# A change to a kernel

A Trainium2 kernel in raw Bass. Each change is traced through the code before it is run; then its result is given, and at the end why.

## The inputs

From the reference program:

~~~python
D_MODEL = 1024
BATCH = 1
SEQ = 1024
DEPTH = 1
CONV_WIDTH = D_MODEL // 2
CONV_K = 3
N_HEADS = 4
HEAD_DIM = D_MODEL // 16
V_DIM = 2 * HEAD_DIM
ATTN_WIDTH = N_HEADS * V_DIM
N_BRANCH = 2
D_FF = 4 * D_MODEL
Q_BLOCK = 128
EPS = 1e-6
IN_WIDTH = 3 * CONV_WIDTH + 3 * ATTN_WIDTH + N_BRANCH * D_MODEL
kernel_name = "hybrid_shortconv_diffattn_alibi_encoder"
_drawn_inputs = setup_inputs
def setup_inputs(seed: int = 0) -> dict:
    key = jax.random.key(seed)
    ks = jax.random.split(key, 12)
    f32 = jnp.float32
    n = lambda k, shp: jax.random.normal(k, shp, dtype=f32)
    return {
        "x": n(ks[0], (BATCH, SEQ, D_MODEL)),
        "w_in": n(ks[1], (DEPTH, D_MODEL, IN_WIDTH)) * D_MODEL ** -0.5,
        "b_gate": 0.01 * n(ks[2], (DEPTH, N_BRANCH, D_MODEL)),
        "conv_w": n(ks[3], (DEPTH, CONV_K, CONV_WIDTH)) * CONV_K ** -0.5,
        "w_conv_out": n(ks[4], (DEPTH, CONV_WIDTH, D_MODEL)) * CONV_WIDTH ** -0.5,
        "lambda_qk": 0.1 * n(ks[5], (DEPTH, 4, HEAD_DIM)),
        "subln_g": 1.0 + 0.02 * n(ks[6], (DEPTH, V_DIM)),
        "w_attn_out": n(ks[7], (DEPTH, ATTN_WIDTH, D_MODEL)) * ATTN_WIDTH ** -0.5,
        "w_o": n(ks[8], (DEPTH, D_MODEL, D_MODEL)) * D_MODEL ** -0.5,
        "norm_g": 1.0 + 0.02 * n(ks[9], (DEPTH, 4, D_MODEL)),
        "w_ff1": n(ks[10], (DEPTH, D_MODEL, D_FF)) * D_MODEL ** -0.5,
        "w_ff2": n(ks[11], (DEPTH, D_FF, D_MODEL)) * D_FF ** -0.5,
    }
def setup_inputs(seed=0):
    import zlib
    import numpy as np
    out = dict(_drawn_inputs(seed))
    spreads = {}
    factors = {'b_gate': 8.0, 'subln_g': 5.575}
    for name, (base, spread) in spreads.items():
        noise = np.random.default_rng([zlib.crc32(name.encode()), seed]).standard_normal(out[name].shape)
        drawn = base * np.exp(spread * noise) if base else spread * noise
        out[name] = __import__('jax').numpy.asarray(drawn.astype(out[name].dtype))
    for name, factor in factors.items():
        out[name] = (out[name] * factor).astype(out[name].dtype)
    return out
~~~

## The kernel

This version passes the check below. Parts that the changes do not touch are left out, as marked.

~~~python
from contextlib import ExitStack
import concourse.bass as bass
from concourse import mybir
ALU = mybir.AluOpType
ACT = mybir.ActivationFunctionType
F32 = mybir.dt.float32
F32R = mybir.dt.float32r
P = 128
D = 1024
S = 1024
KT = D // P
TT = S // P
HALF = 512
NH = S // HALF
CONV_K = 3
CT = D // 2 // P
HEADS = 4
HD = D // 16
QB = S // P
FF = 4 * D
FFC = 4
# ... lines 22 to 24 left out
SCALE = HD ** -0.5
SLOPES = [2.0 ** (-8.0 * (h + 1) / HEADS) for h in range(HEADS)]
RING = 2
PAR_G = 0
PAR_B = PAR_G + 4 * KT
PAR_C = PAR_B + 2 * KT
PAR_S = PAR_C + CONV_K * CT
NPAR = PAR_S + 1
COL_H, COL_B, COL_C = 0, CT * P, 2 * CT * P
COL_Q = 3 * CT * P
# ... lines 35 to 59 stand in the diff
          w_ff1, w_ff2, out):
    ctx = ExitStack()
    def sb(name, shape, dt=F32, scope=None):
        return (scope or ctx).enter_context(nc.sbuf_tensor(name, shape, dt))
    def sem(name):
        return ctx.enter_context(nc.semaphore(name))
    with ctx:
        act_hl = [sb("act_hi", [P, KT, S], F32R), sb("act_lo", [P, KT, S], F32R)]
        w_raw = [sb(f"w_raw{s}", [P, KT, P]) for s in range(RING)]
        w_hl = [[sb(f"w_hi{s}", [P, KT, P], F32R), sb(f"w_lo{s}", [P, KT, P], F32R)] for s in range(RING)]
# ... lines 70 to 79 stand in the diff
        weight2, eps, spare, maxima = small[:, 6:7], small[:, 7:8], small[:, 8:9], small[:, 10:12]
        dots, dot_exp, lam_diff = small[:, 12:14], small[:, 14:16], small[:, 16:17]
        with ExitStack() as scope:
            z = sb("z", [P, CT, S], scope=scope)
            o = sb("o", [P, HEADS, S], scope=scope)
            with ExitStack() as loop_scope:
                table = sb("alibi", [P, 2 * S - P], scope=loop_scope)
# ... lines 87 to 111 stand in the diff
        acc = sb("acc", [P, KT, S])
# ... lines 113 to 119 stand in the diff
        ost = [sb(f"ost{s}", [P, D]) for s in range(2)]
        psum = ctx.enter_context(nc.psum_tensor("psum", [P, 8, HALF], F32))
        SB, TBK = 2, 6
        gates = nc.dram_tensor("gates_scratch", [2, KT, P, S], F32, kind="Internal").ap()
        x_landed = [sem(f"x_landed{t}") for t in range(TT)]
        par_landed = sem("par_landed")
        setup = sem("setup")
        vec_setup = sem("vector_setup")
        par_t = sem("par_transposed")
# ... lines 129 to 135 stand in the diff
        xt_done = sem("x_transposed")
        u_hi = sem("u_hi")
        u_ready = sem("u_ready")
        w_landed = [sem(f"w_landed{s}") for s in range(RING)]
        w_hi = sem("w_hi_ready")
        w_split = sem("w_split")
        proj_done = sem("proj_done")
        qk_hi = sem("qk_hi")
        qk_ready = sem("qk_ready")
# ... lines 145 to 148 left out
        z_ready = sem("z_ready")
        bias_ready = sem("gate_bias_ready")
        gate_ready = sem("gate_ready")
        gate_stored = [sem(f"gate_stored{s}") for s in range(2)]
        tb_done = sem("tb_done")
        tb_hi = sem("tb_hi")
        tb_free = sem("tb_free")
        s_done = sem("scores_done")
        s_read = sem("scores_read")
        table_ready = sem("alibi_scaled")
        max_ready = sem("max_ready")
        exp_done = sem("exp_done")
        combine = sem("combine_steps")
        a_ready = sem("a_ready")
# ... lines 163 to 171 stand in the diff
        gate_landed = [sem(f"gate_landed{s}") for s in range(2)]
        br_done = sem("branches_done")
# ... lines 174 to 202 left out
        stored = [sem(f"stored{s}") for s in range(2)]
        x_tiles = x.rearrange("b (t p) d -> p (b t) d", p=P)
# ... lines 205 to 219 stand in the diff
                eng.wait_ge(semaphore, value)
# ... lines 221 to 259 stand in the diff
            sp.wait_ge(br_done, 4 * KT)
            for t in range(TT):
                sp.dma_start(x2[:, t], x_tiles[:, t]).then_inc(x2_landed, 16)
            with sp.Fori(0, CHUNKS) as i:
                for j in range(FFC):
                    load(i * FF_PANELS + (P_FF + j), j % RING,
                         (w_raw[j % RING][:], w1_t[:, :, bass.ds(i * (FFC * P) + j * P, P)]))
                for j in range(KT // 2):
                    slot = (FFC + j) % RING
# ... lines 269 to 277 left out
        def _(pool):
# ... lines 279 to 290 left out
            with pool.Fori(0, KT) as i:
                for h in range(NH):
                    pool.wait_ge(msq_ready, i * NH + (h + 1))
                    pool.wait_ge(msq_added, i * NH + (h + NH - 1))
                    nc.gpsimd.tensor_tensor(ssq[h][:], ssq[h][:], fsq[h][:], ALU.add).then_inc(msq_added, 1)
# ... lines 296 to 298 left out
        def _(pe):
            pe.sem_inc(m_ready, 2)
            pe.sem_inc(f_ready, 2)
            def product(bank, stat, moving, kts):
                terms = [(kt, a, b) for kt in kts for a, b in PASSES]
                for t, (kt, a, b) in enumerate(terms):
                    mm = nc.tensor.matmul(bank, stat(a, kt), moving(b, kt), start=(t == 0),
# ... lines 306 to 333 stand in the diff
                            pe.wait_ge(qk_ready, i * 4 + (3 + h))
                        elif kind == "h":
                            pe.wait_ge(vt_ready, i * 2 + (1 + h))
                        elif kind == "c":
# ... lines 338 to 361 stand in the diff
                            pe.wait_ge(vt_ready, i * 2 + 2)
                        else:
                            pe.wait_ge(a_ready, i * QB + (n + 1 if n < 7 else 0))
                        wait(pe, tb_free, tb_use(i, kind, n))
                        src = vt if kind == "VT" else e[0]
                        for k in range(TT):
                            mm = nc.tensor.transpose(psum[:, TBK + k // 4, (k % 4) * P:(k % 4 + 1) * P],
                                                     src[:, k * P:(k + 1) * P], ident[:])
                        mm.then_inc(tb_done, 1)
                    elif kind == "AV":
# ... lines 372 to 393 stand in the diff
                    for h in range(NH):
                        for br in range(2):
                            pe.wait_ge(br_read, i * (4 * RING) + (4 * j + 2 * h + br + 1))
                            src = (z_hl, o_hl)[br]
                            product(psum[:, 2 * h + br], lambda a, kt: w_hl[j][a][:, CT * br + kt],
                                    lambda b, kt: src[b][:, kt, half_cols[h]], range(CT)).then_inc(br_done, 1)
            pe.wait_ge(br_read, 4 * KT + 4)
            pe.wait_ge(merged_ready, NH * KT)
            with pe.Fori(0, KT // RING) as i:
                for j in range(RING):
                    pe.wait_ge(w_split, i * RING + (P_WO + j + 1))
# ... lines 405 to 460 left out
            for t in range(TT):
                if t % 4 == 0:
                    pe.wait_ge(y_ready, KT * (t // 4 + 1))
                wait(pe, ost_ready[t % 2], 2 * (t // 2))
                for kt in range(KT):
                    mm = nc.tensor.transpose(psum[:, 2 * (t % 2) + kt // 4, (kt % 4) * P:(kt % 4 + 1) * P],
                                             m[:, kt, t * P:(t + 1) * P], ident[:])
# ... lines 468 to 473 stand in the diff
            def squares(n, src):
                wait(act, sq_summed, n - 1)
                nc.scalar.activation(fsq[n % 2][:], src, ACT.Square).then_inc(sq_ready, 1)
            act.wait_ge(dots_ready, 2)
# ... lines 478 to 511 stand in the diff
                                                 ).then_inc(h_ready, 1)
# ... lines 513 to 527 stand in the diff
                            nc.scalar.activation(e[c][:], e[c][:], ACT.Exp, scale=SCALE, bias=neg_max[:, c:c + 1],
                                                 accum_out=exp_sum[:, c:c + 1]).then_inc(exp_done, 1)
                    elif kind in ("VT", "T"):
# ... lines 531 to 561 stand in the diff
                    split_hi(i * RING + (P_BR + j + 1), (j + 1) % RING, i + (P_BR + j + 1) // RING)
            with act.Fori(0, KT // RING) as i:
                for j in range(RING):
                    for h in range(NH):
# ... lines 566 to 568 left out
                        nc.scalar.activation(fsq[h][:], psum[:, h], ACT.Square).then_inc(msq_ready, 1)
# ... lines 570 to 623 left out
        def _(dve):
            vec = nc.vector
            def lo_part(dst_hl, idx, src, semaphore, gain=None):
                hi, lo = dst_hl[0][idx].bitcast(F32), dst_hl[1][idx]
                if gain is None:
                    return vec.tensor_tensor(lo, src, hi, ALU.subtract).then_inc(semaphore, 1)
                return vec.scalar_tensor_tensor(out=lo, in0=src, scalar=gain, in1=hi, op0=ALU.mult,
                                                op1=ALU.subtract).then_inc(semaphore, 1)
            def split_lo(panel, slot):
                dve.wait_ge(w_hi, panel + 1)
                vec.tensor_tensor(w_hl[slot][1][:], w_raw[slot][:], w_hl[slot][0][:].bitcast(F32), ALU.subtract
                                  ).then_inc(w_split, 1)
            vec.memset(eps, EPS).then_inc(vec_setup, 1)
            dve.wait_ge(par_landed, 16 * 5)
            for c in range(2):
                wait(dve, dots_ready, c)
                vec.tensor_tensor_reduce(out=lq_junk[:], in0=lqk[:, 2 * c], in1=lqk[:, 2 * c + 1], scale=1.0,
                                         scalar=0.0, op0=ALU.mult, op1=ALU.add, accum_out=dots[:, c:c + 1]
                                         ).then_inc(dots_ready, 1)
# ... lines 643 to 655 stand in the diff
                dve.wait_ge(row_rstd, h + 1)
# ... lines 657 to 691 stand in the diff
                                    if tap == 0:
                                        dve.wait_ge(c_ready, i * 2 + 2)
                                        vec.tensor_scalar(one(z, i), win, wc, None, ALU.mult).then_inc(taps, 1)
                                    else:
                                        dve.wait_ge(taps, i * CONV_K + tap)
# ... lines 697 to 708 stand in the diff
                                              ).then_inc(table_ready, 1)
                        if n == 0:
                            dve.wait_ge(table_ready, i + 1)
                        dve.wait_ge(s_done, i * QB + (n + 1))
                        vec.memset(spare, 0.0)
                        start = S - P - P * n
                        for c in range(2):
                            ins = vec.tensor_tensor_reduce(
                                out=e[c][:], in0=psum[:, SB + 2 * c:SB + 2 * c + 2].rearrange("p b c -> p (b c)"),
                                in1=table[:, start:start + S], scale=1.0, scalar=-3.0e38, op0=ALU.add, op1=ALU.max,
                                accum_out=maxima[:, c:c + 1])
# ... lines 720 to 722 left out
                    elif kind == "C":
# ... lines 724 to 727 left out
                        vec.tensor_scalar(weight2, recip[:, 1:2], neg_lam, None, ALU.mult).then_inc(combine, 1)
                        dve.wait_ge(combine, blk * 3 + 2)
                        vec.tensor_scalar(e[1][:], e[1][:], weight2, None, ALU.mult).then_inc(combine, 1)
                        dve.wait_ge(combine, blk * 3 + 3)
                        vec.scalar_tensor_tensor(out=e[0][:], in0=e[0][:], scalar=recip[:, 0:1], in1=e[1][:],
                                                 op0=ALU.mult, op1=ALU.add).then_inc(a_ready, 1)
                    elif kind in ("VT", "T"):
                        dve.wait_ge(tb_hi, i * (QB + 1) + {"VT": 1, "T": 2 + n if n < 7 else 0}[kind])
                        if kind == "VT":
                            lo_part(v_hl, slice(None), tb_tiles, tb_free)
                        else:
# ... lines 739 to 763 stand in the diff
                        n = NH * j + h
                        for br in range(2):
# ... lines 766 to 768 left out
                            vec.scalar_tensor_tensor(out=prod[br][:], in0=gate_in[h][:, br], scalar=1.0,
                                                     in1=psum[:, 2 * h + br], op0=ALU.add, op1=ALU.mult
# ... lines 771 to 873 left out
~~~

## The check

Each version is built for the chip and then run in the instruction-level simulator with its race detector on. The run must end, and the outputs must be finite and agree with the reference within bounds. A version can fail by a data race, a semaphore race, a deadlock, NaN or inf, wrong values, a read of memory that it has not written, or a refusal by the build. The simulator fills memory that was never written with NaN and refuses most reads of bytes that still belong to an earlier tile.

## Change 1, to the kernel above

~~~diff
--- before.py
+++ after.py
@@ -35,25 +35,35 @@
 COL_K = COL_Q + HEADS * P
 COL_V = COL_K + HEADS * P
 COL_G = COL_V + HEADS * P
-OPENING = [("q", 0), ("q", 1), ("k", 0), ("k", 1)]
-OPENING_WITH_TAIL = [("q", 0), ("C", 7), ("q", 1), ("T", 7), ("k", 0), ("AV", 1), ("k", 1)]
-REST = [("v", 0), ("v", 1), ("S", 0), ("M", 0), ("h", 0), ("C", 0), ("VT", 0), ("S", 1), ("h", 1), ("T", 0),
-        ("M", 1), ("c", 0), ("C", 1), ("S", 2), ("c", 1), ("T", 1), ("M", 2), ("b", 0), ("C", 2), ("S", 3),
-        ("b", 1), ("T", 2), ("M", 3), ("g", 0), ("C", 3), ("S", 4), ("g", 1), ("T", 3), ("M", 4), ("g", 2),
-        ("AV", 0), ("C", 4), ("S", 5), ("g", 3), ("T", 4), ("M", 5), ("g", 4), ("C", 5), ("S", 6), ("g", 5),
-        ("T", 5), ("M", 6), ("g", 6), ("C", 6), ("S", 7), ("g", 7), ("T", 6), ("M", 7)]
-TAIL = [("C", 7), ("T", 7), ("AV", 1)]
+TURN = [("q", 0), ("C", 7), ("q", 1), ("T", 7), ("k", 0), ("AV", 1), ("k", 1), ("v", 0), ("O", 1), ("v", 1),
+        ("S", 0), ("h", 0), ("VT", 0), ("M", 0), ("h", 1), ("C", 0), ("S", 1), ("c", 0), ("T", 0), ("M", 1),
+        ("c", 1), ("C", 1), ("S", 2), ("b", 0), ("T", 1), ("M", 2), ("b", 1), ("C", 2), ("S", 3), ("g", 0),
+        ("T", 2), ("M", 3), ("g", 1), ("C", 3), ("S", 4), ("T", 3), ("M", 4), ("g", 2), ("C", 4), ("AV", 0), ("S", 5),
+        ("T", 4), ("M", 5), ("g", 3), ("C", 5), ("O", 0), ("S", 6), ("T", 5), ("M", 6), ("C", 6), ("S", 7), ("T", 6),
+        ("M", 7)]
+FROM_LAST_HEAD = [("C", 7), ("T", 7), ("AV", 1), ("O", 1)]
+FIRST_TURN = [x for x in TURN if x not in FROM_LAST_HEAD]
+AFTER = [[("g", 0), ("C", 7), ("g", 1), ("T", 7), ("g", 2), ("AV", 1), ("ZS", 0), ("ZS", 1), ("g", 3), ("O", 1)],
+         [("ZS", 2), ("ZS", 3), ("g", 0), ("OS", 0), ("OS", 1), ("g", 1), ("OS", 2), ("OS", 3), ("g", 2), ("g", 3)]]
 PANELS = ["q", "k", "v", "h", "c", "b", "g"]
-HEAD_PANELS = 10
+GATE_PANELS = 2
+HEAD_PANELS = len(PANELS) - 1 + GATE_PANELS
 HEAD_UNITS = 2 * HEAD_PANELS
-TB_USES = 11
-TB = {("VT", 0): 0, ("AV", 0): 5, ("AV", 1): 10}
-TB.update({("T", t): 1 + t + (t > 3) for t in range(QB)})
+GATE_TURNS = 2 * KT // GATE_PANELS
+TB = {x: n for n, x in enumerate([x for x in FIRST_TURN if x[0] in ("VT", "T", "AV", "O")]
+                                 + [x for x in FROM_LAST_HEAD if x[0] != "C"])}
+TB_USES = len(TB)
 PASSES = ((0, 0), (0, 1), (1, 0))
-def unit_of(kind, n):
-    return 2 * PANELS.index(kind) + n
+def unit_of(i, kind, n, after=False):
+    if after:
+        return i * (2 * GATE_PANELS) + (2 * HEADS * (len(PANELS) - 1) + n)
+    return i * HEAD_UNITS + (2 * PANELS.index(kind) + n)
+def panel_of(i, kind, n, after=False, ahead=0):
+    per, first = (GATE_PANELS, HEADS * (len(PANELS) - 1)) if after else (HEAD_PANELS, PANELS.index(kind))
+    j = first + n // 2 + ahead
+    return i * per + j, j % RING, i * (per // RING) + j // RING
 def tb_use(i, kind, n):
-    return i * TB_USES + (TB[kind, n] - (TB_USES if (kind, n) in (("T", 7), ("AV", 1)) else 0))
+    return (i - ((kind, n) in FROM_LAST_HEAD)) * TB_USES + TB[kind, n]
 def one(ap, i):
     return ap[:, bass.ds(i, 1)].rearrange("p o c -> p (o c)")
 def build(nc, x, w_in, b_gate, conv_w, w_conv_out, lambda_qk, subln_g, w_attn_out, w_o, norm_g,
@@ -70,10 +80,11 @@
         ident = sb("ident", [P, P])
         ones = sb("ones", [P, P])
         par = sb("par", [P, NPAR + 2])
-        bhalf = sb("bhalf", [P, 2 * KT])
-        gate_bias = sb("gate_bias", [P, 4])
+        gate_bias = sb("gate_bias", [P, GATE_PANELS])
         stats = sb("stats", [P, 2 * TT])
         small = sb("small", [P, 20])
+        staging = [sb(f"staging{s}", [P, HALF]) for s in range(2)]
+        dev = sb("dev", [P, HALF])
         neg_lam = par[:, NPAR:NPAR + 1]
         sub_gain = par[:, NPAR + 1:NPAR + 2]
         neg_max, exp_sum, recip = small[:, 0:2], small[:, 2:4], small[:, 4:6]
@@ -87,25 +98,23 @@
                 inner = sb("inner", [P, S + 2], scope=loop_scope)
                 with ExitStack() as s1:
                     xn = sb("xn", [P, TT, D], scope=s1)
-                    xsq = sb("xsq", [P, D], scope=s1)
+                    xsq = [sb(f"xsq{s}", [P, D], scope=s1) for s in range(2)]
                     par_rows = sb("par_rows", [NPAR, P], scope=s1)
                     lqk = sb("lqk", [P, 4, HD], scope=s1)
                     lq_junk = sb("lq_junk", [P, HD], scope=s1)
                 with ExitStack() as s2:
-                    q_hl = [sb("q_hi", [P, S], F32R, s2), sb("q_lo", [P, S], F32R, s2)]
-                    k_hl = [sb("k_hi", [P, S], F32R, s2), sb("k_lo", [P, S], F32R, s2)]
-                    vt = sb("vt", [P, S], scope=s2)
+                    q_st = [sb(f"q_stack{c}", [P, S], F32R, s2) for c in range(2)]
+                    k_st = [sb(f"k_stack{c}", [P, S], F32R, s2) for c in range(2)]
+                    k_lo = sb("k_lo", [P, S], F32R, s2)
                     v_hl = [sb("v_hi", [P, TT, P], F32R, s2), sb("v_lo", [P, TT, P], F32R, s2)]
                     e = [sb(f"e{c}", [P, S], scope=s2) for c in range(2)]
+                    vt = e[1]
                     at_hl = [sb("at_hi", [P, TT, HALF], F32R, s2), sb("at_lo", [P, TT, HALF], F32R, s2)]
-                    gate_out = [sb(f"gate_out{s}", [P, HALF], scope=s2) for s in range(2)]
             with ExitStack() as s3:
                 z_hl = [sb("z_hi", [P, CT, S], F32R, s3), sb("z_lo", [P, CT, S], F32R, s3)]
                 o_hl = [sb("o_hi", [P, HEADS, S], F32R, s3), sb("o_lo", [P, HEADS, S], F32R, s3)]
                 gate_in = [sb(f"gate_in{s}", [P, 2, HALF], scope=s3) for s in range(2)]
                 prod = [sb(f"prod{s}", [P, HALF], scope=s3) for s in range(3)]
-                osq = [sb(f"osq{s}", [P, HALF], scope=s3) for s in range(2)]
-                odev = sb("odev", [P, HALF], scope=s3)
         m = sb("m", [P, KT, S])
         with ExitStack() as s4:
             x2 = sb("x2", [P, TT, D], scope=s4)
@@ -113,7 +122,6 @@
         relu = [sb(f"relu{s}", [P, HALF]) for s in range(2)]
         fsq = [sb(f"fsq{s}", [P, HALF]) for s in range(2)]
         ssq = [sb(f"ssq{s}", [P, HALF]) for s in range(2)]
-        dev = sb("dev", [P, HALF])
         rstd = sb("rstd", [P, HALF])
         with ExitStack() as s5:
             f_hl = [sb("f_hi", [P, FFC, S], F32R, s5), sb("f_lo", [P, FFC, S], F32R, s5)]
@@ -129,7 +137,7 @@
         par_ready = sem("par_ready")
         dots_ready = sem("lambda_dots_ready")
         dot_exp_ready = sem("lambda_exp_ready")
-        row_sums = sem("row_sums")
+        row_sums = [sem(f"row_sums{s}") for s in range(2)]
         row_dev = sem("row_deviations")
         row_rstd = sem("row_rstd")
         xn_ready = sem("x_normed")
@@ -163,9 +171,7 @@
         zhi_ready = sem("z_hi_ready")
         zlo_ready = sem("z_lo_ready")
         osq_ready = sem("o_squares_ready")
-        osum_done = sem("o_sums_done")
         odev_ready = sem("o_deviations_ready")
-        orstd_ready = sem("o_rstd_ready")
         o_scaled = sem("o_scaled")
         ohi_ready = sem("o_hi_ready")
         olo_ready = sem("o_lo_ready")
@@ -205,15 +211,17 @@
         out_tiles = out.rearrange("b (t p) d -> p (b t) d", p=P)
         w_in_t, w_co_t, w_ao_t, w_o_t, w1_t, w2_t = (
             w.rearrange("l (k p) n -> p (l k) n", p=P) for w in (w_in, w_conv_out, w_attn_out, w_o, w_ff1, w_ff2))
-        P_BR = HEADS * HEAD_PANELS
+        P_BR = HEADS * (len(PANELS) - 1) + 2 * KT
         P_WO = P_BR + KT
         P_FF = P_WO + KT
         FF_PANELS = FFC + KT // 2
         P_END = P_FF + CHUNKS * FF_PANELS
-        O_UNITS = HEADS * NH
+        GATE_UNITS = 2 * GATE_PANELS
         FF1_UNITS, FF2_UNITS = NH * FFC, NH * KT
         FF_UNITS = FF1_UNITS + FF2_UNITS
         tb_tiles = psum[:, TBK:TBK + 2].rearrange("p b (k c) -> p (b k) c", c=P)
+        own = [slice(c * HD, (c + 1) * HD) for c in range(2)]
+        other = [own[1], own[0]]
         half_cols = [slice(h * HALF, (h + 1) * HALF) for h in range(NH)]
         def wait(eng, semaphore, value):
             if not isinstance(value, int) or value > 0:
@@ -221,39 +229,44 @@
         block = ctx.enter_context(nc.Block())
         @block.sync
         def _(sp):
-            for t in range(TT):
-                sp.dma_start(xn[:, t], x_tiles[:, t]).then_inc(x_landed[t], 16)
-                if t == 0:
-                    for src, a, b in ((norm_g, PAR_G, PAR_B), (b_gate, PAR_B, PAR_C), (conv_w, PAR_C, PAR_S)):
-                        sp.dma_start(par_rows[a:b, :], src.rearrange("l n (k c) -> (l n k) c", c=P)
-                                     ).then_inc(par_landed, 16)
-                    sp.dma_start(par_rows[PAR_S:NPAR, :], subln_g).then_inc(par_landed, 16)
-                    sp.dma_start(lqk[:].rearrange("p n c -> p (n c)"),
-                                 lambda_qk.rearrange("l n c -> l (n c)").to_broadcast([P, 4 * HD])
-                                 ).then_inc(par_landed, 16)
             def load(panel, slot, *pairs):
                 wait(sp, w_split, panel - (RING - 1))
                 for dst, src in pairs:
                     sp.dma_start(dst, src).then_inc(w_landed[slot], 32 // len(pairs))
-            def head_panels(i):
-                columns = [(COL_Q, 1), (COL_K, 1), (COL_V, 1), (COL_H, 1), (COL_C, 1), (COL_B, 1)]
-                columns += [(COL_G + g * P, 4) for g in range(4)]
-                for j, (col, stride) in enumerate(columns):
-                    load(i * HEAD_PANELS + j, j % RING,
-                         (w_raw[j % RING][:], w_in_t.rearrange("p k (b c) -> p k b c", c=P)
-                          [:, :, bass.ds(i * stride + col // P, 1)].rearrange("p k b c -> p k (b c)")))
-            head_panels(0)
+            def w_in_panel(panel, slot, column):
+                load(panel, slot, (w_raw[slot][:], w_in_t.rearrange("p k (b c) -> p k b c", c=P)
+                                   [:, :, bass.ds(column, 1)].rearrange("p k b c -> p k (b c)")))
+            def head_panels(i, js):
+                columns = [i + col // P for col in (COL_Q, COL_K, COL_V, COL_H, COL_C, COL_B)]
+                columns += [i * GATE_PANELS + (COL_G // P + g) for g in range(GATE_PANELS)]
+                for j in js:
+                    w_in_panel(i * HEAD_PANELS + j, j % RING, columns[j])
+            for h in range(NH):
+                for t in range(h * TT // NH, (h + 1) * TT // NH):
+                    sp.dma_start(xn[:, t], x_tiles[:, t]).then_inc(x_landed[t], 16)
+                head_panels(0, [h])
+            head_panels(0, range(NH, HEAD_PANELS))
             with sp.Fori(1, HEADS) as i:
-                head_panels(i)
-            with sp.Fori(0, KT // RING) as i:
+                head_panels(i, range(HEAD_PANELS))
+            with sp.Fori(HEADS, GATE_TURNS) as i:
+                for g in range(GATE_PANELS):
+                    w_in_panel(i * GATE_PANELS + (P_BR - 2 * KT + g), g % RING, i * GATE_PANELS + (COL_G // P + g))
+            def branch_panels(i):
                 for j in range(RING):
                     cols = bass.ds(i * (RING * P) + j * P, P)
                     load(i * RING + (P_BR + j), j, (w_raw[j][:, 0:CT], w_co_t[:, :, cols]),
                          (w_raw[j][:, CT:KT], w_ao_t[:, :, cols]))
                     for h in range(NH):
+                        if isinstance(i, int):
+                            sp.wait_ge(gate_stored[h], 16 * (KT + i * RING + j + 1))
                         sp.wait_ge(br_read, i * (4 * RING) + 4 * j + 2 * h + 2)
                         sp.dma_start(gate_in[h][:], gates[:, bass.ds(i * RING + j, 1), :, half_cols[h]]
                                      .rearrange("b o p c -> p (b o) c")).then_inc(gate_landed[h], 16)
+            branch_panels(0)
+            for h in range(NH):
+                sp.wait_ge(gate_stored[h], 16 * 2 * KT)
+            with sp.Fori(1, KT // RING) as i:
+                branch_panels(i)
             with sp.Fori(0, KT // RING) as i:
                 for j in range(RING):
                     load(i * RING + (P_WO + j), j, (w_raw[j][:], w_o_t[:, :, bass.ds(i * (RING * P) + j * P, P)]))
@@ -306,28 +319,26 @@
                                           stop=(t == len(terms) - 1))
                 return mm
             pe.wait_ge(par_landed, 16 * 5)
-            pe.wait_ge(setup, 5)
+            pe.wait_ge(setup, 3)
             nc.tensor.transpose(psum[:, 7, 0:NPAR], par_rows[:], ident[0:NPAR, 0:NPAR]).then_inc(par_t, 1)
-            for h in range(NH):
+            def turn_x(h):
                 pe.wait_ge(xn_ready, (h + 1) * (TT // NH))
                 for kt in range(KT):
                     n = h * KT + kt
                     wait(pe, u_ready, n - 3)
                     for t in range(4):
-                        mm = nc.tensor.transpose(psum[:, n % 4, t * P:(t + 1) * P],
+                        mm = nc.tensor.transpose(psum[:, SB + n % 4, t * P:(t + 1) * P],
                                                  xn[:, 4 * h + t, kt * P:(kt + 1) * P], ident[:])
                     mm.then_inc(xt_done, 1)
-            pe.wait_ge(u_ready, NH * KT)
-            def walk(i, steps):
+            def walk(i, steps, after=False):
                 for kind, n in steps:
                     if kind in PANELS:
-                        u = unit_of(kind, n)
-                        j, h = u // 2, u % 2
-                        slot = j % RING
+                        h = n % NH
+                        panel, slot, _ = panel_of(i, kind, n, after)
                         if h == 0:
-                            pe.wait_ge(w_split, i * HEAD_PANELS + (j + 1))
+                            pe.wait_ge(w_split, panel + 1)
                         if kind == "q":
-                            wait(pe, gate_ready, i * 8 - (1 - h))
+                            wait(pe, gate_ready, i * GATE_UNITS - (1 - h))
                         elif kind == "k":
                             pe.wait_ge(qk_ready, i * 4 + (1 + h))
                         elif kind == "v":
@@ -338,24 +349,24 @@
                             pe.wait_ge(h_ready, i * 2 + (1 + h))
                         elif kind == "b":
                             pe.wait_ge(c_ready, i * 2 + (1 + h))
-                        elif n < 2:
+                        elif n < 2 and not after:
                             pe.wait_ge(z_ready, i * 2 + (1 + h))
                         else:
-                            pe.wait_ge(gate_ready, i * 8 + (n - 1))
+                            pe.wait_ge(gate_ready, i * GATE_UNITS + (n - 1))
                         product(psum[:, h], lambda a, kt: w_hl[slot][a][:, kt],
                                 lambda b, kt: act_hl[b][:, kt, half_cols[h]], range(KT)).then_inc(proj_done, 1)
                     elif kind == "S":
                         if n == 0:
                             pe.wait_ge(qk_ready, i * 4 + 4)
                         wait(pe, s_read, i * QB + n)
-                        for a, b in PASSES:
+                        for c in range(2):
                             for half in range(NH):
-                                for c in range(2):
-                                    rows = slice(c * HD, (c + 1) * HD)
-                                    mm = nc.tensor.matmul(psum[:, SB + 2 * c + half],
-                                                          q_hl[a][rows, n * P:(n + 1) * P],
-                                                          k_hl[b][rows, half_cols[half]],
-                                                          start=((a, b) == PASSES[0]), stop=((a, b) == PASSES[-1]))
+                                nc.tensor.matmul(psum[:, SB + 2 * c + half], q_st[c][:, n * P:(n + 1) * P],
+                                                 k_st[c][:, half_cols[half]], start=True, stop=False)
+                        for half in range(NH):
+                            for c in range(2):
+                                mm = nc.tensor.matmul(psum[:, SB + 2 * c + half], q_st[c][own[c], n * P:(n + 1) * P],
+                                                      k_lo[own[c], half_cols[half]], start=False, stop=True)
                         mm.then_inc(s_done, 1)
                     elif kind in ("VT", "T"):
                         if kind == "VT":
@@ -372,22 +383,28 @@
                         pe.wait_ge(tb_free, tb_use(i, kind, n))
                         product(psum[:, TBK], lambda a, kt: v_hl[a][:, kt], lambda b, kt: at_hl[b][:, kt],
                                 range(TT)).then_inc(tb_done, 1)
-            walk(0, OPENING + REST)
+                    elif kind == "O":
+                        pe.wait_ge(osq_ready, i * 2 - n + 1)
+                        pe.wait_ge(tb_free, tb_use(i, kind, n))
+                        nc.tensor.matmul(psum[:, TBK], ones[:], dev[:], start=True, stop=True).then_inc(tb_done, 1)
+            turn_x(0)
+            pe.wait_ge(u_ready, KT)
+            walk(0, FIRST_TURN[:1])
+            turn_x(1)
+            pe.wait_ge(u_ready, NH * KT)
+            walk(0, FIRST_TURN[1:])
             with pe.Fori(1, HEADS) as i:
-                walk(i, OPENING_WITH_TAIL + REST)
-            walk(HEADS, TAIL)
-            for s in range(2):
-                pe.wait_ge(gate_stored[s], 16 * 4 * HEADS)
+                walk(i, TURN)
+            walk(HEADS, AFTER[0], True)
+            pe.wait_ge(s_read, HEADS * QB)
             pe.wait_ge(tb_free, HEADS * TB_USES)
             pe.sem_inc(br_read, 4)
-            for n in range(O_UNITS):
-                pe.wait_ge(osq_ready, n + 1)
-                wait(pe, odev_ready, n - 1)
-                nc.tensor.matmul(psum[:, TBK + n % 2], ones[:], osq[n % 2][:], start=True, stop=True
-                                 ).then_inc(osum_done, 1)
-            pe.wait_ge(gate_ready, 8 * HEADS)
+            walk(HEADS + 1, AFTER[1], True)
+            with pe.Fori(HEADS + len(AFTER), GATE_TURNS) as i:
+                walk(i, [("g", n) for n in range(GATE_UNITS)], True)
+            pe.wait_ge(gate_ready, GATE_TURNS * GATE_UNITS)
             pe.wait_ge(zlo_ready, CT)
-            pe.wait_ge(olo_ready, O_UNITS)
+            pe.wait_ge(olo_ready, HEADS)
             with pe.Fori(0, KT // RING) as i:
                 for j in range(RING):
                     pe.wait_ge(w_split, i * RING + (P_BR + j + 1))
@@ -468,6 +485,11 @@
                 mm.then_inc(yt_done, 1)
         @block.scalar
         def _(act):
+            for src, a, b in ((norm_g, PAR_G, PAR_B), (b_gate, PAR_B, PAR_C), (conv_w, PAR_C, PAR_S)):
+                act.dma_start(par_rows[a:b, :], src.rearrange("l n (k c) -> (l n k) c", c=P)).then_inc(par_landed, 16)
+            act.dma_start(par_rows[PAR_S:NPAR, :], subln_g).then_inc(par_landed, 16)
+            act.dma_start(lqk[:].rearrange("p n c -> p (n c)"),
+                          lambda_qk.rearrange("l n c -> l (n c)").to_broadcast([P, 4 * HD])).then_inc(par_landed, 16)
             def split_hi(panel, slot, turns):
                 act.wait_ge(w_landed[slot], turns * 32 + 32)
                 nc.scalar.activation(w_hl[slot][0][:], w_raw[slot][:], ACT.Copy).then_inc(w_hi, 1)
@@ -478,34 +500,41 @@
             nc.scalar.activation(dot_exp, dots, ACT.Exp).then_inc(dot_exp_ready, 1)
             act.wait_ge(vec_setup, 1)
             for h in range(NH):
-                for t in range(4 * h, 4 * h + 4):
+                for t in range(4 * h, 4 * h + 4, 2):
                     act.wait_ge(x_landed[t], 16)
-                    wait(act, row_sums, t)
-                    nc.scalar.activation(xsq[:], xn[:, t], ACT.Square, accum_out=stats[:, t:t + 1]
-                                         ).then_inc(row_sums, 1)
-                act.wait_ge(row_sums, 4 * h + 4)
+                    wait(act, row_sums[0], t // 2)
+                    nc.scalar.activation(xsq[0][:], xn[:, t], ACT.Square, accum_out=stats[:, t:t + 1]
+                                         ).then_inc(row_sums[0], 1)
+                for s in range(2):
+                    act.wait_ge(row_sums[s], 2 * h + 2)
                 nc.scalar.activation(stats[:, TT + 4 * h:TT + 4 * h + 4], stats[:, 4 * h:4 * h + 4], ACT.Sqrt,
                                      bias=eps, scale=1.0 / D).then_inc(row_dev, 1)
-            act.wait_ge(par_ready, 1)
-            for h in range(NH):
+                if h == 0:
+                    split_hi(0, 0, 0)
+                    act.wait_ge(par_ready, 1)
                 for kt in range(KT):
                     n = h * KT + kt
                     act.wait_ge(xt_done, n + 1)
-                    nc.scalar.activation(act_hl[0][:, kt, half_cols[h]], psum[:, n % 4], ACT.Copy,
+                    nc.scalar.activation(act_hl[0][:, kt, half_cols[h]], psum[:, SB + n % 4], ACT.Copy,
                                          scale=par[:, PAR_G + kt:PAR_G + kt + 1]).then_inc(u_hi, 1)
             nc.scalar.preload_act_table(ACT.Exp)
-            split_hi(0, 0, 0)
-            def walk(i, steps):
+            def walk(i, steps, after=False):
                 for kind, n in steps:
                     if kind in PANELS:
-                        u = unit_of(kind, n)
-                        j, h = u // 2, u % 2
+                        h = n % NH
                         if kind not in "cb" or h == 0:
-                            act.wait_ge(proj_done, i * HEAD_UNITS + (u + 1))
-                        if kind in "qk":
-                            nc.scalar.activation((q_hl if kind == "q" else k_hl)[0][:, half_cols[h]], psum[:, h],
-                                                 ACT.Copy).then_inc(qk_hi, 1)
+                            act.wait_ge(proj_done, unit_of(i, kind, n, after) + 1)
+                        if kind == "q":
+                            for c in range(2):
+                                ins = nc.scalar.activation(q_st[c][own[c], half_cols[h]], psum[own[c], h], ACT.Copy)
+                            ins.then_inc(qk_hi, 1)
+                        elif kind == "k":
+                            for c in range(2):
+                                for rows in (own[c], other[c]):
+                                    ins = nc.scalar.activation(k_st[c][rows, half_cols[h]], psum[own[c], h], ACT.Copy)
+                            ins.then_inc(qk_hi, 1)
                         elif kind == "v":
+                            wait(act, a_ready, i * QB)
                             nc.scalar.activation(vt[:, half_cols[h]], psum[:, h], ACT.Copy).then_inc(vt_ready, 1)
                         elif kind == "h":
                             nc.scalar.activation(inner[:, 1 + h * HALF:1 + (h + 1) * HALF], psum[:, h], ACT.Copy
@@ -513,15 +542,14 @@
                         elif kind == "g":
                             if n == 0:
                                 act.wait_ge(bias_ready, i + 1)
-                            wait(act, gate_stored[h], i * 64 + 16 * (n // 2))
-                            nc.scalar.activation(gate_out[h][:], psum[:, h], ACT.Tanh, scale=0.5,
+                            wait(act, gate_stored[h], i * (16 * GATE_PANELS) + 16 * (n // 2))
+                            nc.scalar.activation(staging[h][:], psum[:, h], ACT.Tanh, scale=0.5,
                                                  bias=gate_bias[:, n // 2:n // 2 + 1]).then_inc(gate_ready, 1)
-                            act.wait_ge(gate_ready, i * 8 + (n + 1))
-                            act.dma_start(one(gates.rearrange("b k p s -> p (b k) s"), i * 4 + n // 2)[:, half_cols[h]],
-                                          gate_out[h][:]).then_inc(gate_stored[h], 16)
+                            act.wait_ge(gate_ready, i * GATE_UNITS + (n + 1))
+                            act.dma_start(one(gates.rearrange("b k p s -> p (b k) s"), i * GATE_PANELS + n // 2)
+                                          [:, half_cols[h]], staging[h][:]).then_inc(gate_stored[h], 16)
                         if h == 0:
-                            split_hi(i * HEAD_PANELS + (j + 1), (j + 1) % RING,
-                                     i * (HEAD_PANELS // RING) + (j + 1) // RING)
+                            split_hi(*panel_of(i, kind, n, after, 1))
                     elif kind == "M":
                         act.wait_ge(max_ready, i * QB + (n + 1))
                         for c in range(2):
@@ -531,31 +559,31 @@
                         act.wait_ge(tb_done, tb_use(i, kind, n) + 1)
                         dst = v_hl[0][:] if kind == "VT" else at_hl[0][:, :, (n % 4) * P:(n % 4 + 1) * P]
                         nc.scalar.activation(dst, tb_tiles, ACT.Copy).then_inc(tb_hi, 1)
-            walk(0, OPENING + REST)
+                    elif kind == "AV":
+                        wait(act, o_scaled, i * 2 - n)
+                        act.wait_ge(tb_done, tb_use(i, kind, n) + 1)
+                        nc.scalar.activation(dev[:], psum[:, TBK], ACT.Square).then_inc(osq_ready, 1)
+                    elif kind == "O":
+                        act.wait_ge(tb_done, tb_use(i, kind, n) + 1)
+                        nc.scalar.activation(dev[:], psum[:, TBK], ACT.Sqrt, bias=eps, scale=1.0 / (2 * HD)
+                                             ).then_inc(odev_ready, 1)
+                    elif kind == "ZS":
+                        act.wait_ge(z_ready, NH * HEADS)
+                        act.wait_ge(s_read, QB * HEADS)
+                        nc.scalar.activation(z_hl[0][:, n], z[:, n], ACT.Copy).then_inc(zhi_ready, 1)
+                    elif kind == "OS":
+                        act.wait_ge(tb_free, HEADS * TB_USES)
+                        act.wait_ge(o_scaled, 2 * n + 2)
+                        nc.scalar.activation(o_hl[0][:, n], o[:, n], ACT.Copy).then_inc(ohi_ready, 1)
+            walk(0, FIRST_TURN)
             with act.Fori(1, HEADS) as i:
-                walk(i, OPENING_WITH_TAIL + REST)
-            walk(HEADS, TAIL)
-            act.wait_ge(tb_free, HEADS * TB_USES)
-            for s in range(2):
-                act.wait_ge(gate_stored[s], 16 * 4 * HEADS)
-            for ct in range(CT):
-                nc.scalar.activation(z_hl[0][:, ct], z[:, ct], ACT.Copy).then_inc(zhi_ready, 1)
+                walk(i, TURN)
+            for n, steps in enumerate(AFTER):
+                walk(HEADS + n, steps, True)
+            nc.scalar.preload_act_table(ACT.Tanh)
+            with act.Fori(HEADS + len(AFTER), GATE_TURNS) as i:
+                walk(i, [("g", n) for n in range(GATE_UNITS)], True)
             nc.scalar.preload_act_table(ACT.Sqrt)
-            def o_square(n):
-                wait(act, osum_done, n - 1)
-                nc.scalar.activation(osq[n % 2][:], o[:, n // NH, half_cols[n % NH]], ACT.Square
-                                     ).then_inc(osq_ready, 1)
-            o_square(0)
-            for n in range(O_UNITS):
-                if n + 1 < O_UNITS:
-                    o_square(n + 1)
-                act.wait_ge(osum_done, n + 1)
-                wait(act, orstd_ready, n)
-                nc.scalar.activation(odev[:], psum[:, TBK + n % 2], ACT.Sqrt, bias=eps, scale=1.0 / (2 * HD)
-                                     ).then_inc(odev_ready, 1)
-                act.wait_ge(o_scaled, n + 1)
-                nc.scalar.activation(o_hl[0][:, n // NH, half_cols[n % NH]], o[:, n // NH, half_cols[n % NH]],
-                                     ACT.Copy).then_inc(ohi_ready, 1)
             with act.Fori(0, KT // RING) as i:
                 for j in range(RING):
                     act.wait_ge(br_done, i * (4 * RING) + (4 * j + 1))
@@ -643,13 +671,23 @@
             dve.wait_ge(par_t, 1)
             vec.tensor_copy(par[:, 0:NPAR], psum[:, 7, 0:NPAR]).then_inc(par_ready, 1)
             dve.wait_ge(par_ready, 1)
-            vec.tensor_scalar(bhalf[:], par[:, PAR_B:PAR_C], 0.5, None, ALU.mult).then_inc(vec_setup, 1)
             vec.tensor_scalar(sub_gain, par[:, PAR_S:NPAR], 1.0 - LAM_INIT, None, ALU.mult).then_inc(vec_setup, 1)
+            dve.wait_ge(setup, 5)
+            vec.scalar_tensor_tensor(out=table[:], in0=table[:], scalar=-1.0, in1=table[:], op0=ALU.mult,
+                                     op1=ALU.min).then_inc(vec_setup, 1)
+            dve.wait_ge(vec_setup, 3)
+            vec.tensor_scalar(table[:], table[:], SLOPES[0] / SCALE, None, ALU.mult).then_inc(table_ready, 1)
             dve.wait_ge(dot_exp_ready, 1)
             vec.tensor_tensor(lam_diff, dot_exp[:, 1:2], dot_exp[:, 0:1], ALU.subtract).then_inc(vec_setup, 1)
             dve.wait_ge(vec_setup, 4)
             vec.tensor_scalar(neg_lam, lam_diff, -LAM_INIT, None, ALU.add).then_inc(vec_setup, 1)
             for h in range(NH):
+                for t in range(4 * h + 1, 4 * h + 4, 2):
+                    dve.wait_ge(x_landed[t], 16)
+                    wait(dve, row_sums[1], t // 2)
+                    vec.tensor_tensor_reduce(out=xsq[1][:], in0=xn[:, t], in1=xn[:, t], scale=1.0, scalar=0.0,
+                                             op0=ALU.mult, op1=ALU.add, accum_out=stats[:, t:t + 1]
+                                             ).then_inc(row_sums[1], 1)
                 dve.wait_ge(row_dev, h + 1)
                 cols = slice(TT + 4 * h, TT + 4 * h + 4)
                 vec.reciprocal(stats[:, cols], stats[:, cols]).then_inc(row_rstd, 1)
@@ -657,35 +695,32 @@
                 for t in range(4 * h, 4 * h + 4):
                     vec.tensor_scalar(xn[:, t], xn[:, t], stats[:, TT + t:TT + t + 1], None, ALU.mult
                                       ).then_inc(xn_ready, 1)
-            dve.wait_ge(setup, 5)
-            vec.scalar_tensor_tensor(out=table[:], in0=table[:], scalar=-1.0, in1=table[:], op0=ALU.mult,
-                                     op1=ALU.min).then_inc(vec_setup, 1)
-            dve.wait_ge(vec_setup, 6)
-            vec.tensor_scalar(table[:], table[:], SLOPES[0] / SCALE, None, ALU.mult).then_inc(table_ready, 1)
-            for h in range(NH):
+                if h == 0:
+                    split_lo(0, 0)
                 for kt in range(KT):
                     n = h * KT + kt
                     dve.wait_ge(u_hi, n + 1)
-                    lo_part(act_hl, (slice(None), kt, half_cols[h]), psum[:, n % 4], u_ready,
+                    lo_part(act_hl, (slice(None), kt, half_cols[h]), psum[:, SB + n % 4], u_ready,
                             par[:, PAR_G + kt:PAR_G + kt + 1])
-            split_lo(0, 0)
-            def walk(i, steps):
+            def walk(i, steps, after=False):
                 for kind, n in steps:
                     if kind in PANELS:
-                        u = unit_of(kind, n)
-                        j, h = u // 2, u % 2
+                        h = n % NH
+                        u = unit_of(i, kind, n, after)
                         cols = half_cols[h]
                         if kind in "qk":
-                            dve.wait_ge(qk_hi, i * 4 + (u + 1))
-                            lo_part(q_hl if kind == "q" else k_hl, (slice(None), cols), psum[:, h], qk_ready)
+                            dve.wait_ge(qk_hi, i * 4 + (2 * "qk".index(kind) + h + 1))
+                            for c in range(2):
+                                hi = (q_st if kind == "q" else k_st)[c][own[c], cols].bitcast(F32)
+                                lo = q_st[c][other[c], cols] if kind == "q" else k_lo[own[c], cols]
+                                ins = vec.tensor_tensor(lo, psum[own[c], h], hi, ALU.subtract)
+                            ins.then_inc(qk_ready, 1)
                         elif kind == "c":
-                            dve.wait_ge(proj_done, i * HEAD_UNITS + (u + 1))
+                            dve.wait_ge(proj_done, u + 1)
                             dve.wait_ge(h_ready, i * 2 + (h + 1))
                             span = inner[:, 1 + h * HALF:1 + (h + 1) * HALF]
                             vec.tensor_tensor(span, psum[:, h], span, ALU.mult).then_inc(c_ready, 1)
-                            if h == 0:
-                                vec.tensor_copy(gate_bias[:], bhalf[:, bass.ds(i * 4, 4)]).then_inc(bias_ready, 1)
-                            else:
+                            if h == 1:
                                 for tap in range(CONV_K):
                                     wc = par[:, bass.ds(i + (PAR_C + tap * CT), 1)]
                                     win = inner[:, tap:tap + S]
@@ -697,12 +732,16 @@
                                         vec.scalar_tensor_tensor(out=one(z, i), in0=win, scalar=wc, in1=one(z, i),
                                                                  op0=ALU.mult, op1=ALU.add).then_inc(taps, 1)
                         elif kind == "b":
-                            dve.wait_ge(proj_done, i * HEAD_UNITS + (u + 1))
+                            dve.wait_ge(proj_done, u + 1)
                             dve.wait_ge(taps, i * CONV_K + CONV_K)
                             vec.tensor_tensor(one(z, i)[:, cols], psum[:, h], one(z, i)[:, cols], ALU.mult
                                               ).then_inc(z_ready, 1)
+                        if (kind, n) == (("g", 0) if after else ("c", 0)):
+                            wait(dve, gate_ready, i * GATE_UNITS)
+                            vec.tensor_scalar(gate_bias[:], par[:, bass.ds(i * GATE_PANELS + PAR_B, GATE_PANELS)], 0.5,
+                                              None, ALU.mult).then_inc(bias_ready, 1)
                         if h == 0:
-                            split_lo(i * HEAD_PANELS + (j + 1), (j + 1) % RING)
+                            split_lo(*panel_of(i, kind, n, after, 1)[:2])
                     elif kind == "M":
                         if n == 0 and not isinstance(i, int):
                             vec.tensor_scalar(table[:], table[:], SLOPES[1] / SLOPES[0], None, ALU.mult
@@ -739,25 +778,30 @@
                             lo_part(at_hl, (slice(None), slice(None), slice((n % 4) * P, (n % 4 + 1) * P)), tb_tiles,
                                     tb_free)
                     elif kind == "AV":
-                        dve.wait_ge(tb_done, tb_use(i, kind, n) + 1)
+                        dve.wait_ge(osq_ready, i * 2 - n + 1)
                         vec.tensor_scalar(one(o, i - n)[:, half_cols[n]], psum[:, TBK], 1.0, None, ALU.mult
                                           ).then_inc(tb_free, 1)
-            walk(0, OPENING + REST)
+                    elif kind == "O":
+                        k = i * 2 - n
+                        dve.wait_ge(odev_ready, k + 1)
+                        vec.reciprocal(dev[:], dev[:]).then_inc(tb_free, 1)
+                        dve.wait_ge(tb_free, tb_use(i, kind, n) + 1)
+                        span = one(o, i - n)[:, half_cols[n]]
+                        vec.scalar_tensor_tensor(out=span, in0=span, scalar=sub_gain, in1=dev[:], op0=ALU.mult,
+                                                 op1=ALU.mult).then_inc(o_scaled, 1)
+                    elif kind == "ZS":
+                        dve.wait_ge(zhi_ready, n + 1)
+                        lo_part(z_hl, (slice(None), n), z[:, n], zlo_ready)
+                    elif kind == "OS":
+                        dve.wait_ge(ohi_ready, n + 1)
+                        lo_part(o_hl, (slice(None), n), o[:, n], olo_ready)
+            walk(0, FIRST_TURN)
             with dve.Fori(1, HEADS) as i:
-                walk(i, OPENING_WITH_TAIL + REST)
-            walk(HEADS, TAIL)
-            for ct in range(CT):
-                dve.wait_ge(zhi_ready, ct + 1)
-                lo_part(z_hl, (slice(None), ct), z[:, ct], zlo_ready)
-            for n in range(O_UNITS):
-                span = o[:, n // NH, half_cols[n % NH]]
-                dve.wait_ge(odev_ready, n + 1)
-                vec.reciprocal(prod[0][:], odev[:]).then_inc(orstd_ready, 1)
-                dve.wait_ge(orstd_ready, n + 1)
-                vec.scalar_tensor_tensor(out=span, in0=span, scalar=sub_gain, in1=prod[0][:], op0=ALU.mult,
-                                         op1=ALU.mult).then_inc(o_scaled, 1)
-                dve.wait_ge(ohi_ready, n + 1)
-                lo_part(o_hl, (slice(None), n // NH, half_cols[n % NH]), span, olo_ready)
+                walk(i, TURN)
+            for n, steps in enumerate(AFTER):
+                walk(HEADS + n, steps, True)
+            with dve.Fori(HEADS + len(AFTER), GATE_TURNS) as i:
+                walk(i, [("g", n) for n in range(GATE_UNITS)], True)
             with dve.Fori(0, KT // RING) as i:
                 for j in range(RING):
                     for h in range(NH):
~~~

### Trace

1. Hunks in order.
- Schedule: OPENING/REST/TAIL become `TURN`, `FIRST_TURN`, `AFTER`; 8 panels per head; `TB`, `unit_of`, `panel_of`, `tb_use` redone.
- Buffers: `bhalf`, `gate_out`, own `vt`, `osq`, `odev` go; `staging` and `dev` become permanent; `q_st`, `k_st`, `k_lo`; `vt = e[1]`; two `xsq`.
- Semaphores: `row_sums` doubled; `osum_done` and `orstd_ready` removed.
- SP: weight loads interleave with x; gate turns 4..7; `branch_panels`.
- PE: x transposes move to banks 2..5, `setup` wait 3, stacked scores, kind "O".
- ACT: parameter DMAs, half of the row sums, q/k copies, AV/O/ZS/OS.
- DVE: early table, the other row sums, q/k low parts, AV/O/ZS/OS.

2. Panel counts. Turn i of 0..3 uses panels 8i..8i+7, ending at 31. An after turn i=4 gives j=24, panel 4·2+24=32, slot 0, turns 4+12=16; panel 32 is indeed load 16 of slot 0. Unit: 4·4+48=64=4·16. Last split: i=7, g2, ahead=1 gives j=26, panel 40, turns 7+13=20. `P_BR` = 24+16 = 40. SP loads `i * GATE_PANELS + (P_BR - 2 * KT + g)`, 32 at i=4 and 39 at the end. Projections in TURN run q,k,v,h,c,b,g in panel order, so `proj_done` counts match.

3. TB numbers. VT 0, T0..T3 1..4, AV0 5, T4 6, O0 7, T5 8, T6 9, T7 10, AV1 11, O1 12; 13 uses. In turn 1, T7 gets use 10, O1 gets 12, VT then 13. After turn 4, O1 is use 51, so `HEADS * TB_USES` = 52 is reached exactly. `tb_hi` keeps 9 per head.

4. Prologue. Can PE's q0 before `turn_x(1)` hang? It needs `w_split` 1 and `u_ready` 8. ACT does `split_hi(0, 0, 0)` and DVE `split_lo(0, 0)` in h=0, before the kt loop; SP loads panel 0 after tiles 0..3. Panel 2 waits `w_split` 1. q0 uses bank 0, while x uses banks 2..5 and n=4 waits `u_ready` 1. ACT drains q0 only after all 16 `xt_done`, so writing `q_st` over the old `xn` bytes comes after PE's last read. No cycle.

5. Row sums. ACT t=0,2,4,6 waits 0,1,2,3 on `row_sums[0]`; DVE t=1,3,5,7 likewise on its own. ACT waits for 2, then 4, on both before Sqrt. DVE rescales `xn` only after `row_dev`, so both squarings have read it. `vec_setup`: eps 1, sub_gain 2, table 3, lam_diff 4; the waits for 3 and 4 fit.

6. `setup` 3: is `ident` complete at the third increment? The pool lines are left out. `ones`, `inner` and the table are covered anyway: DVE waits for 5 before producing any `u_ready`, which PE awaits.

7. Scores. `q_st[c]` holds hi on own rows and lo on the others; `k_st[c]` holds hi on both. The 128-row product is hi·hi+lo·hi, then `k_lo[own[c]]` adds hi·lo. All three PASSES are present. Four starts hit four different banks, each closed once; neighbouring 64-row matmuls of c=0 and c=1 go to different banks. The DVE subtraction has one PSUM and one SBUF input; outputs on the other 64 rows start at 0 or 64. ACT moves halves the same way. The Trainium skill's VectorE page treats input and output start quadrants as independent, except two SBUF inputs, which do not occur here.

8. `vt` as e[1]. Who else holds those bytes? C7 of the previous head reads them; ACT v waits `a_ready` 8i. M0 overwrites them after DVE's VT step, which waits `tb_hi`, itself after `tb_done`. For T(n) and M(n+1), TURN always has T first. That closes the alias.

9. `dev`. k=2i−n runs 0..7 in order O0(0), O1(1), O0(1)... ACT Square waits `o_scaled` k, so DVE has finished with `dev`. PE O waits `osq_ready` k+1; ACT Sqrt waits its `tb_done`, after PE read `dev`. DVE multiplies after `tb_free` use+1. Bank 6 at AV: DVE waits `osq_ready`, so ACT's read is over; PE's next write waits `tb_free`.

10. Gates. `gate_bias` is rewritten after `gate_ready` 4i; par columns reach i=7: 14,15. `gate_stored` wait 32i+16(n//2) leaves one store per slot in flight. PE g0 after i=4 waits 15, the g2 of turn 3, right for bank 0; q uses 4i−1 and 4i. `branch_panels(0)` waits 144 and 160, stores 9 and 10, covering gates j and 8+j; then 256. Panel 40 is issued before those waits, and the gate panels to 39 earlier still, so SP blocks nothing.

11. Overlays, in bytes from the loop base: table 0, inner 7680, q_st 11784, k_st 19976, k_lo 28168, v 32264, e 40456, at_hi 48648, at_lo 65032..81416. z_hi is 0..16384, z_lo to 32768, o_hi to 49152, o_lo to 65536, gate_in to 73728, prod to 79872. ZS waits `z_ready` 8 and `s_read` 32, ending use of table, inner, q and k. z_lo[3] reaches v_hi at 32264, but DVE runs it in `AFTER[1]`, after its AV1 step saw `osq_ready`. OS waits `tb_free` 52. gate_in waits `br_read`, raised by PE only after `tb_free` 52.

12. Space. Permanent: 65536+8192+16384+1024+252+8+64+80+4096+2048 = 97684. z and o add 32768, the loop 81416: 211868. The limit of about 212,800 leaves about 900; rounding tensors to 32 bytes costs about 70. The late stage: 97684+32768+32768+12288+2048+32768 = 210324. It fits.

13. Order in a turn. PE S1 needs M0's `s_read`, T0 needs C0, VT needs O1's `tb_free`; in every engine's list the producer stands earlier. OS supplies `olo_ready` 4 and ZS `zlo_ready` 4, matching PE's waits; `gate_ready` ends at 32.

14. Forecast: a pass. The riskiest new access is the overlay of z_lo[3] and the o buffers on v, e and at, closed by DVE's AV1 wait and `act.wait_ge(tb_free, HEADS * TB_USES)`. What remains is the unseen third `setup` increment and the narrow margin of about 900 bytes.

Verdict before the run: it passes the check (chance of passing: 83 in 100).

### Result

The version passed the check.

## Why change 1 passed

A near version failed with a data race:

~~~text
PsumBankConflict: PSUM bank conflict (core 0): DVE READ(psum) and the earlier Activation READ(psum) both use PSUM bank 6, partitions 0-31, and nothing orders them: the earlier instruction is Activation instruction #75 and engine DVE is only synchronized with Activation instructions through #74.
Prior Instruction I-3294 : ACT Activation wait:S[tb_done]>=6 out=[dt.float32@dev_set:[[512, 128], [1, 512]]] in=[dt.float32@psum_set+3072:[[4096, 128], [1, 512]], 0, 1, 0] func=ActivationFunctionType.Square  update:S[o_squares_ready]++1
[cut]
~~~

From that version to this one:

~~~diff
--- before.py
+++ after.py
@@ -252,5 +252,5 @@
                 for g in range(GATE_PANELS):
                     w_in_panel(i * GATE_PANELS + (P_BR - 2 * KT + g), g % RING, i * GATE_PANELS + (COL_G // P + g))
-            with sp.Fori(0, KT // RING) as i:
+            def branch_panels(i):
                 for j in range(RING):
                     cols = bass.ds(i * (RING * P) + j * P, P)
@@ -258,8 +258,14 @@
                          (w_raw[j][:, CT:KT], w_ao_t[:, :, cols]))
                     for h in range(NH):
-                        sp.wait_ge(gate_stored[h], i * (16 * RING) + 16 * (KT + j + 1))
+                        if isinstance(i, int):
+                            sp.wait_ge(gate_stored[h], 16 * (KT + i * RING + j + 1))
                         sp.wait_ge(br_read, i * (4 * RING) + 4 * j + 2 * h + 2)
                         sp.dma_start(gate_in[h][:], gates[:, bass.ds(i * RING + j, 1), :, half_cols[h]]
                                      .rearrange("b o p c -> p (b o) c")).then_inc(gate_landed[h], 16)
+            branch_panels(0)
+            for h in range(NH):
+                sp.wait_ge(gate_stored[h], 16 * 2 * KT)
+            with sp.Fori(1, KT // RING) as i:
+                branch_panels(i)
             with sp.Fori(0, KT // RING) as i:
                 for j in range(RING):
@@ -368,6 +374,4 @@
                         else:
                             pe.wait_ge(a_ready, i * QB + (n + 1 if n < 7 else 0))
-                        if (kind, n) == ("T", 4):
-                            pe.wait_ge(osq_ready, i * 2 + 1)
                         wait(pe, tb_free, tb_use(i, kind, n))
                         src = vt if kind == "VT" else e[0]
@@ -775,5 +779,5 @@
                                     tb_free)
                     elif kind == "AV":
-                        dve.wait_ge(tb_done, tb_use(i, kind, n) + 1)
+                        dve.wait_ge(osq_ready, i * 2 - n + 1)
                         vec.tensor_scalar(one(o, i - n)[:, half_cols[n]], psum[:, TBK], 1.0, None, ALU.mult
                                           ).then_inc(tb_free, 1)
~~~

The change moves the square of `o` into the head loop, so bank 6 after `AV` has two readers: ACT's `ACT.Square` of `psum[:, TBK]` and DVE's scaled copy into `o`. In the near version PE's `tb_done` releases both. The line that separates them here is DVE's `dve.wait_ge(osq_ready, i * 2 - n + 1)`: ACT increments `osq_ready` when the Square completes, and only then does DVE read.

The near version had `dve.wait_ge(tb_done, tb_use(i, kind, n) + 1)` there. For the first `AV`, `tb_use` is 5, so both engines waited for 6. The message shows this: the ACT Square waits for `tb_done` >= 6, and DVE's read of bank 6 is ordered with ACT only through #74 while the Square is #75. The DVE instruction is not printed; it is likely the `AV` `tensor_scalar`.

The near version's PE wait on `osq_ready` before `("T", 4)` only kept PE from overwriting the bank. It is redundant now, because `tb_free` follows `osq_ready`.

The rule comes from the message, and the Trainium skill's PSUM page agrees: two reads by different engines of one bank and quadrant must be ordered, and unordered ones can collide on trn2. Neither version was run on a chip. The `gate_stored` edits to `branch_panels` do not concern this message.

The trace in hindsight. The forecast was right. Step 9 decided it: "DVE waits osq_ready, so ACT's read is over; PE's next write waits tb_free" is the ordering that the near version lacked. Its counts hold: k = 2i−n runs 0 to 7, and the first `AV` is use 5. Recounted: 13 uses per head and 52 in all; panels 32 and 40; loop buffers end at 81416; totals 211868 and 210324 bytes. Step 6 rested on left-out pool lines for the third `setup` increment, and step 12 on a guess of about 70 bytes of rounding. The pass settles both for this build and simulator. Step 7's outputs on the other 64 rows also passed there; chip behaviour is not run.

To carry over. When a change gives a PSUM result a second reader of the same bank and quadrant on another engine, check that one reader waits for the other's completion and not only for the matmul's semaphore, and that the next write to the bank follows both reads.
